# A change to a kernel

A Trainium2 kernel in raw Bass. Each change is traced through the code before it is run; then its result is given, and at the end why.

## The inputs

From the reference program:

~~~python
D_MODEL = 1024
BATCH = 1
SEQ = 512
DEPTH = 2
RET_HEADS = 4
RET_QK_DIM = 128
RET_V_DIM = 256
RET_QK_W = RET_HEADS * RET_QK_DIM
RET_V_W = RET_HEADS * RET_V_DIM
RET_CHUNK = 128
ROPE_BASE = 10000.0
POOL_WINDOWS = (2, 4, 8, 16)
POOL_GROUPS = 4
POOL_GROUP_DIM = D_MODEL // 8
POOL_W = POOL_GROUPS * POOL_GROUP_DIM
N_BRANCH = 2
IN_W = 2 * RET_QK_W + 2 * RET_V_W + POOL_W + N_BRANCH * D_MODEL
IN_SPLITS = (RET_QK_W, 2 * RET_QK_W, 2 * RET_QK_W + RET_V_W, 2 * RET_QK_W + 2 * RET_V_W,
             2 * RET_QK_W + 2 * RET_V_W + POOL_W, 2 * RET_QK_W + 2 * RET_V_W + POOL_W + D_MODEL)
N_EXPERTS = 16
N_GROUPS = 4
EXPERTS_PER_GROUP = N_EXPERTS // N_GROUPS
TOP_K = 2
D_EXPERT = D_MODEL // 2
MOE_BLOCK = 256
EPS = 1e-6
kernel_name = "hybrid_retention_pool_grouped_moe_adaln"
_drawn_inputs = setup_inputs
def setup_inputs(seed: int = 0) -> dict:
    key = jax.random.key(seed)
    ks = jax.random.split(key, 20)
    f32 = jnp.float32
    nrm = lambda k, shape, sc: jax.random.normal(k, shape, f32) * sc
    return {
        "x": nrm(ks[0], (BATCH, SEQ, D_MODEL), 1.0),
        "c": nrm(ks[1], (BATCH, D_MODEL), 1.0),
        "w_ada": nrm(ks[2], (DEPTH, D_MODEL, 6 * D_MODEL), 0.5 * D_MODEL ** -0.5),
        "b_ada": nrm(ks[3], (DEPTH, 6 * D_MODEL), 0.02),
        "norm1_g": 1.0 + nrm(ks[4], (DEPTH, D_MODEL), 0.02),
        "norm2_g": 1.0 + nrm(ks[5], (DEPTH, D_MODEL), 0.02),
        "w_in": nrm(ks[6], (DEPTH, D_MODEL, IN_W), D_MODEL ** -0.5),
        "w_ret_o": nrm(ks[7], (DEPTH, RET_V_W, D_MODEL), RET_V_W ** -0.5),
        "pool_w": nrm(ks[8], (DEPTH, POOL_GROUPS, POOL_GROUP_DIM, POOL_GROUP_DIM), POOL_GROUP_DIM ** -0.5),
        "pool_scale": 1.0 + nrm(ks[9], (DEPTH, POOL_W), 0.1),
        "w_pool_o": nrm(ks[10], (DEPTH, POOL_W, D_MODEL), POOL_W ** -0.5),
        "w_out": nrm(ks[11], (DEPTH, D_MODEL, D_MODEL), D_MODEL ** -0.5),
        "w_router": nrm(ks[12], (D_MODEL, N_EXPERTS), D_MODEL ** -0.5),
        "b_router": nrm(ks[13], (N_EXPERTS,), 0.01),
        "w_e_gate": nrm(ks[14], (DEPTH, N_EXPERTS, D_MODEL, D_EXPERT), D_MODEL ** -0.5),
        "w_e_up": nrm(ks[15], (DEPTH, N_EXPERTS, D_MODEL, D_EXPERT), D_MODEL ** -0.5),
        "w_e_down": nrm(ks[16], (DEPTH, N_EXPERTS, D_EXPERT, D_MODEL), D_EXPERT ** -0.5),
        "final_g": 1.0 + nrm(ks[17], (D_MODEL,), 0.02),
    }
def setup_inputs(seed=0):
    import zlib
    import numpy as np
    out = dict(_drawn_inputs(seed))
    spreads = {}
    factors = {}
    for name, (base, spread) in spreads.items():
        noise = np.random.default_rng([zlib.crc32(name.encode()), seed]).standard_normal(out[name].shape)
        drawn = base * np.exp(spread * noise) if base else spread * noise
        out[name] = __import__('jax').numpy.asarray(drawn.astype(out[name].dtype))
    for name, factor in factors.items():
        out[name] = (out[name] * factor).astype(out[name].dtype)
    return out
~~~

## The kernel

This version passes the check below. Parts that the changes do not touch are left out, as marked.

~~~python
from contextlib import ExitStack
import numpy as np
import concourse.bass as bass
from concourse import mybir
F32 = mybir.dt.float32
F32R = mybir.dt.float32r
I32 = mybir.dt.int32
ALU = mybir.AluOpType
ACT = mybir.ActivationFunctionType
AX = mybir.AxisListType.X
P = 128
D = 1024
T = 512
DEPTH = 2
NT = T // P
HEADS = 4
DK = 128
DV = 256
WINDOWS = (2, 4, 8, 16)
NE = 16
NG = 4
EPS = 1e-6
CAP = 128
LEVELS = T // CAP
NOV = 2 * T // CAP - 1
NSLOT = (NE + NOV) * CAP
GROUPS = [("q", 4), ("k", 4), ("v0", 4), ("v1", 4), ("u", 4), ("g0", 4), ("g1", 4), ("ap0", 4), ("P0", 2),
# ... lines 28 to 33 left out
MIX = sum(n for _, n in GROUPS)
EXP = 12
PROD = MIX + EXP * NE
NADA = 12
ADA_PIECES = 4
RAW_SLOTS = 8
W_SLOTS = 4
PRE = 4 * ADA_PIECES
RAW_MIX = MIX + NADA * ADA_PIECES
# ... lines 43 to 53 left out
STREAM = layer_stream()
RAW_OF_W = {s[1]: r for r, s in enumerate(STREAM) if s[0] == "w"}
# ... lines 56 to 112 left out
def build(nc, w, x_in, c_in, consts, rotary, ada_rows, pool_w, pool_scale, final_g, out):
# ... lines 114 to 116 left out
    y_rows = nc.dram_tensor("y_rows", (NSLOT, D), F32, kind="Internal").ap()
    with ExitStack() as ctx:
        def sem(name):
            return ctx.enter_context(nc.semaphore(name))
        at = (nc.sbuf_base + 63) // 64 * 64
# ... lines 122 to 125 left out
        def sb(name, shape, dtype, offset):
            return nc.alloc_sbuf_tensor_at(name, shape, dtype, offset=offset)
# ... lines 128 to 130 left out
        hT_hi = sb("hT_hi", [P, 8, T], F32R, region(16))
        hT_lo = sb("hT_lo", [P, 8, T], F32R, region(16))
        A = region(32)
# ... lines 134 to 138 left out
        yT_lo = sb("yT_lo", [P, 8, T], F32R, A + 16384)
        xg = sb("xg", [P, 2, D], F32, A)
        xgT_hi = sb("xgT_hi", [P, 2, D], F32R, A + 8192)
        xgT_lo = sb("xgT_lo", [P, 2, D], F32R, A + 16384)
# ... lines 143 to 149 stand in the diff
        o_w = sb("o_w", [P, 1024], F32, A + 12288)
        o_sig = sb("o_sig", [P, 2, 256], F32, A + 16384)
        o_hid = sb("o_hid", [P, 512], F32, A + 18432)
        o_hidT = sb("o_hidT", [P, 4, P], F32, A + 20480)
        hot = sb("hot", [P, 2, NT, P], F32, A + 24576)
        B = region(16)
        y = sb("y", [P, NT, D], F32, B)
# ... lines 157 to 162 stand in the diff
        rope = sb("rope", [P, 2, NT, DK], F32, C)
        u = sb("u", [P, NT, 512], F32, C)
        mixT = sb("mixT", [P, 4, T], F32, C + 8192)
# ... lines 166 to 171 left out
        h_nat = sb("h_nat", [P, 2, D], F32, Dr)
        sig_ret = sb("sig_ret", [P, NT, 512], F32, Dr)
        shift_row = sb("shift_row", [P, D], F32, region(4))
        scale_row = sb("scale_row", [P, D], F32, region(4))
        gate_row = sb("gate_row", [P, D], F32, region(4))
# ... lines 177 to 179 left out
        tmp = sb("tmp", [P, 2, 512], F32, region(4))
        const = sb("const", [P, NCONST], F32, region((NCONST * 4 + 1023) // 1024))
        pw = sb("pw", [P, 4, P], F32, region(2))
        def small(name, n, dtype=F32):
            return sb(name, [P, n], dtype, region(((n * 4 + 63) // 64) * 64 / 1024))
        router_at = A + 8192
        def router_small(name, n):
            nonlocal router_at
            router_at += (n * 4 + 63) // 64 * 64
            return sb(name, [P, n], F32, router_at - (n * 4 + 63) // 64 * 64)
        pscale = small("pscale", 4)
        cond = small("cond", 8)
        cond_raw = small("cond_raw", 8)
        wr_hi = small("wr_hi", 8 * NE, F32R)
        wr_lo = small("wr_lo", 8 * NE, F32R)
        y_ss = small("y_ss", 16)
        y_std = small("y_std", 16)
        y_rs = small("y_rs", 16)
# ... lines 198 to 203 stand in the diff
        s4b = router_small("s4b", 16)
        rt = router_small("rt", 64)
        pairs = router_small("pairs", 96)
        r1 = router_small("r1", 4)
        top = router_small("top", 8)
        wts = small("wts", 8)
# ... lines 210 to 213 left out
        ovn = router_small("ovn", 16)
# ... lines 215 to 222 left out
        ov_base = small("ov_base", 1)
        slot_i = small("slot_i", 8, I32)
        idx = small("idx", 16, I32)
        ov_range = small("ov_range", 2, I32)
        ov_expert = small("ov_expert", NOV, I32)
        o_idx = small("o_idx", 1, I32)
        idx_next = small("idx_next", 2, I32)
        assert at <= 229344, at
        def k(name):
            o, n = CONST_AT[name]
            return const[:, o:o + n]
        ps = ctx.enter_context(nc.psum_tensor("ps", [P, 8, 512], F32))
        ident = k("ident")
# ... lines 236 to 238 left out
        w_used = sem("w_used")
# ... lines 240 to 243 left out
        unit_free = sem("unit_free")
# ... lines 245 to 249 left out
        x_std_ready = sem("x_std_ready")
        h_ready = sem("h_ready")
# ... lines 252 to 263 left out
        x_added = sem("x_added")
        x_final = sem("x_final")
        ada_mac = sem("ada_mac")
        ada_sum = sem("ada_sum")
        ada_row_ready = sem("ada_row_ready")
        ada_add_landed = sem("ada_add_landed")
        mod_stored = [sem(f"mod_stored{i}") for i in range(2)]
        x_saved = sem("x_saved")
        x_back = sem("x_back")
        rope_landed = sem("rope_landed")
        pw_landed = sem("pw_landed")
# ... lines 275 to 280 stand in the diff
        chosen_ready = sem("chosen_ready")
        pos_ready = sem("pos_ready")
        hot_ready = sem("hot_ready")
        idx_sum = sem("idx_sum")
        idx_ready = sem("idx_ready")
# ... lines 286 to 290 left out
        hid_ready = sem("hid_ready")
        hidT_ready = sem("hidT_ready")
# ... lines 293 to 300 stand in the diff
        ov_y = sem("ov_y")
        norm_done = sem("norm_done")
# ... lines 303 to 314 left out
        def unit_value(l, name, n):
            return l * NUNIT + (UNIT0[name] + n + 1)
        OV_STEPS = 22
        FILLS = 16 * -(-NOV * CAP // T)
        def apart(eng):
            eng.sem_inc(steps, 1)
# ... lines 321 to 327 left out
        def overflow_blocks(eng, l):
            apart(eng)
            start = eng.value_load(ov_range[0:1, 0:1], min_val=0, max_val=DEPTH * NOV)
            count = eng.value_load(ov_range[0:1, 1:2], min_val=0, max_val=NOV)
            return start, count
# ... lines 333 to 339 stand in the diff
            act.activation(cond[:], cond_raw[:], ACT.Sigmoid).then_inc(cond_sig, 1)
            def hi(l, q, r):
# ... lines 342 to 352 stand in the diff
                act.activation(dst, ps[:, bank].rearrange("p (a b) -> p a b", a=4) if len(dst.shape) == 3 else ps[:, bank],
                               ACT.Copy, scale=scale).then_inc(unit_hi, 1)
            def transposed_hi(l, name, dst, tiles, quads):
                n = 0
                for t in tiles:
                    for j in quads:
                        unit_hi_half(l, name, n, dst[:, 4 * j:4 * j + 4, t * P:(t + 1) * P])
                        n += 1
            def retention_head(l, h):
                for n in range(3):
                    i = 3 * h + n
                    act.wait_ge(kv_used, l * 12 + (i + 1 + 2))
                    act.activation(state[:, n], kv_sum[:, n], ACT.Copy, scale=GAMMA_C[h]).then_inc(state_ready, 1)
                for n in range(NT):
                    act.wait_ge(y_read, l * 16 + (4 * h + n + 1 + 2))
                    act.activation(y_sq[:], y[:, n, h * DV:(h + 1) * DV], ACT.Square,
                                   accum_out=y_ss[:, 4 * h + n:4 * h + n + 1])
# ... lines 370 to 373 left out
            def head_deviations(l, pair):
                act.activation(y_std[:, 8 * pair:8 * pair + 8], y_ss[:, 8 * pair:8 * pair + 8], ACT.Sqrt,
                               bias=k("eps"), scale=1.0 / DV).then_inc(y_std_ready, 1)
# ... lines 377 to 381 left out
            def read_group(l, g):
                name = NAMES[g]
                for t in range(NT):
                    if name in ("v0", "v1"):
                        half = int(name[1])
# ... lines 387 to 424 left out
            def expert(l, e, odd, last):
                E = l * NE + e
                q0 = l * PROD + e * EXP
# ... lines 428 to 436 left out
                def hidT(half):
                    act.wait_ge(hidT_ready, E * 2 + (half + 1))
                    act.activation(hidT_hi[:, 256 * half:256 * half + 256], ps[:, 6 + half, 0:256],
                                   ACT.Copy).then_inc(hidT_hi_ready, 1)
# ... lines 441 to 452 left out
                if not last:
                    hi_e(12)
                    hi_e(13)
# ... lines 456 to 476 stand in the diff
                        if LAST[NAMES[g]] == q:
                            read_group(l, g)
# ... lines 479 to 489 stand in the diff
                apart(act)
                with act.Fori(0, NE // 2 - 1) as j:
                    expert(l, j * 2, 0, False)
# ... lines 493 to 499 stand in the diff
                    with act.Fori(0, count) as slot:
                        b = slot + before
                        act.wait_ge(ov_step, b * OV_STEPS + 13)
                        for half in range(2):
# ... lines 504 to 518 stand in the diff
            v.sem_inc(y_read, 2)
            v.sem_inc(gated, 2)
# ... lines 521 to 528 left out
            v.sem_inc(x_final, NT)
            def lo(l, q, r):
                v.wait_ge(w_hi_ready, l * PROD + (q + 1))
                v.tensor_tensor(w_lo[:, q % W_SLOTS], raw[:, r % RAW_SLOTS], w_hi[:, q % W_SLOTS],
                                ALU.subtract).then_inc(raw_used, 1)
# ... lines 534 to 547 left out
            def ada_finish(a_all, scale):
# ... lines 549 to 554 left out
                one.then_inc(ada_row_ready, 1)
            for a in range(4):
# ... lines 557 to 559 left out
                             4 * a)
# ... lines 561 to 576 stand in the diff
                    if t >= 1:
                        for j in range(2):
                            unit_lo_half(l, name, 2 * (t - 1) + j, hT_hi, hT_lo, t - 1, j)
                for j in range(2):
                    unit_lo_half(l, name, 2 * (NT - 1) + j, hT_hi, hT_lo, NT - 1, j)
            def unit_lo_half(l, name, n, dst_hi, dst_lo, t, j):
# ... lines 583 to 585 left out
                v.tensor_tensor(dst_lo[where], ps[:, bank].rearrange("p (a b) -> p a b", a=4), dst_hi[where],
                                ALU.subtract).then_inc(unit_free, 1)
            def acc_wait(l, g, t):
                if t < 3:
                    v.wait_ge(acc_ready, l * (3 * NGROUP) + (3 * g + t + 1))
                else:
                    v.wait_ge(w_used, w_done(l, LAST[NAMES[g]]))
# ... lines 593 to 719 left out
            def route_tokens(l):
                lg3 = lg[:].rearrange("p (t e) -> p t e", e=NE)
# ... lines 722 to 733 left out
                def tt(dst, a, b, op):
                    one = v.tensor_tensor(dst, a, b, op)
                    v.drain()
                    return one
                def first_largest(dst3, src3, biggest, n, rev):
                    tt(dst3, src3, wide(biggest, n), ALU.is_equal)
                    tt(dst3, dst3, rev.unsqueeze(1).broadcast_to([P, NT, n]), ALU.mult)
                    v.tensor_reduce(r1[:], dst3, AX, ALU.max)
# ... lines 742 to 748 stand in the diff
                v.tensor_tensor(lg3, lg3, wide(r1[:]), ALU.subtract).then_inc(max_off, 1)
                v.wait_ge(exp_done, l + 1)
                v.tensor_reduce(r1[:], pr3, AX, ALU.add)
# ... lines 752 to 776 left out
                v.tensor_tensor(chosen[:], hot1[:], hot2[:], ALU.add).then_inc(chosen_ready, 1)
# ... lines 778 to 781 left out
                v.tensor_tensor(wts[:, 0:4], top[:, 0:4], r1[:], ALU.mult)
                v.tensor_tensor(wts[:, 4:8], top[:, 4:8], r1[:], ALU.mult)
# ... lines 784 to 796 stand in the diff
                    v.drain()
                for j in range(2):
# ... lines 799 to 804 stand in the diff
                v.drain()
# ... lines 806 to 830 left out
                tt(rt3, rt3, k("ecap").unsqueeze(1).broadcast_to([P, NT, NE]), ALU.add)
                tt(pos3, rt3, pos3, ALU.add)
                for j in range(2):
# ... lines 834 to 844 stand in the diff
                    cols = slice(512 * j, 512 * j + 512)
                    v.tensor_tensor(xgT_lo[:, slot, cols], ps[:, 4 + j], xgT_hi[:, slot, cols],
                                    ALU.subtract).then_inc(xgT_lo_ready, 1)
            def expert(l, e, odd, last):
                E = l * NE + e
                q0 = l * PROD + e * EXP
                def lo_e(n):
                    r = 12 * odd + n
                    v.wait_ge(w_hi_ready, q0 + (MIX + n + 1))
                    v.tensor_tensor(w_lo[:, n % W_SLOTS], raw[:, r % RAW_SLOTS], w_hi[:, n % W_SLOTS],
                                    ALU.subtract).then_inc(raw_used, 1)
                def hidden(half):
                    v.wait_ge(act_sig, E * 2 + (half + 1))
# ... lines 858 to 860 left out
                    v.tensor_tensor(hid[:, 256 * half:256 * half + 256], s, ps[:, half, 256:512],
                                    ALU.mult).then_inc(hid_ready, 1)
                def hidT(half):
                    v.wait_ge(hidT_hi_ready, E * 2 + (half + 1))
                    cols = slice(256 * half, 256 * half + 256)
# ... lines 866 to 879 left out
                if not last:
                    lo_e(12)
                    lo_e(13)
# ... lines 883 to 892 stand in the diff
                        if LAST[NAMES[g]] == q:
                            read_group(l, g)
                            misc(l, NAMES[g])
# ... lines 896 to 906 stand in the diff
                    expert(l, j * 2 + 1, 1, False)
                expert(l, NE - 2, 0, False)
                expert(l, NE - 1, 1, True)
                before, count = overflow_blocks(v, l)
                with v.If(count > 0):
                    v.wait_ge(w_used, l * PROD + (PROD + W_SLOTS))
                    apart(v)
                    with v.Fori(0, count) as slot:
# ... lines 915 to 920 left out
                        v.tensor_scalar(ov_base[:], ov_base[:], float(CAP), None, ALU.add).then_inc(ov_step, 1)
                        v.wait_ge(ov_step, b * OV_STEPS + 2)
                        v.tensor_copy(o_idx[:], ps[:, 6, 0:1]).then_inc(ov_step, 1)
                        v.wait_ge(ov_step, b * OV_STEPS + 4)
                        v.tensor_copy(o_xT[:, 0:4], ps[:, 4].rearrange("p (a b) -> p a b", a=4))
                        v.tensor_copy(o_xT[:, 4:8], ps[:, 5].rearrange("p (a b) -> p a b", a=4)).then_inc(ov_step, 1)
                        v.wait_ge(ov_step, b * OV_STEPS + 14)
# ... lines 928 to 930 left out
                        for half in range(2):
                            one = v.tensor_tensor(o_hid[:, 256 * half:256 * half + 256], o_sig[:, half],
                                                  ps[:, half, 256:512], ALU.mult)
                        one.then_inc(ov_step, 1)
# ... lines 935 to 959 stand in the diff
        def _(pe):
            pe.sem_inc(w_used, W_SLOTS)
            pe.sem_inc(xgT_ready, 2)
            pe.wait_ge(consts_landed, 16)
            def three_passes(dst, a_hi, a_lo, b_hi, b_lo, start, stop):
                pe.matmul(dst, a_lo, b_hi, start=start, stop=False)
                pe.matmul(dst, a_hi, b_lo, start=False, stop=False)
                return pe.matmul(dst, a_hi, b_hi, start=False, stop=stop)
            def group(l, g):
# ... lines 969 to 974 left out
                for j in range(n):
# ... lines 976 to 978 left out
                    for t in range(NT):
                        if j == 0:
                            pe.wait_ge(acc_free, l * (4 * NGROUP) + (4 * g + t + 1))
                        for i in range(2):
                            cols = slice(t * P, (t + 1) * P)
                            w_cols = slice(512 * i, 512 * i + 512)
                            mm = three_passes(ps[:, t], left_hi[:, 2 * j + i, cols], left_lo[:, 2 * j + i, cols],
                                              w_hi[:, s, w_cols], w_lo[:, s, w_cols],
                                              j == 0 and i == 0, j == n - 1 and i == 1)
                        if j == n - 1 and t < 3:
                            mm.then_inc(acc_ready, 1)
                    mm.then_inc(w_used, 1)
            def unit(l, name, n):
                pe.wait_ge(unit_free, l * NUNIT + (UNIT0[name] + n + 1))
                return ps[:, 4 + (UNIT0[name] + n) % 2]
            def units_done(l, name):
                n = UNITS[name]
                pe.wait_ge(unit_free, l * NUNIT + (UNIT0[name] + n + 2))
            def transposes(l, name, n, src):
                bank = unit(l, name, n)
# ... lines 999 to 1010 stand in the diff
                        cols = slice(n * P, (n + 1) * P)
                        one = pe.matmul(ps[:, 4 + h % 2, cols], kT[:, h, cols], qT[:, h, cols], start=True, stop=True)
# ... lines 1013 to 1099 left out
            def expert(l, e, odd, last):
                E = l * NE + e
                q0 = l * PROD + e * EXP
# ... lines 1103 to 1105 left out
                def gate_up(n):
                    half, j = n // 4, n % 4
# ... lines 1108 to 1110 left out
                    for i in range(2):
                        a = slice((2 * j + i) * P, (2 * j + i + 1) * P)
                        b = slice(512 * i, 512 * i + 512)
                        mm = three_passes(ps[:, half], xgT_hi[:, odd, a], xgT_lo[:, odd, a], w_hi[:, n % W_SLOTS, b],
                                          w_lo[:, n % W_SLOTS, b], j == 0 and i == 0, j == 3 and i == 1)
                    mm.then_inc(w_used, 1)
                def down(n):
# ... lines 1118 to 1123 left out
                    for i in range(2):
                        a = slice(j * P, (j + 1) * P)
                        b = slice(512 * i, 512 * i + 512)
                        mm = three_passes(ps[:, 2 + i], hidT_hi[:, a], hidT_lo[:, a], w_hi[:, n % W_SLOTS, b],
                                          w_lo[:, n % W_SLOTS, b], j == 0, j == 3)
                    mm.then_inc(w_used, 1)
                def hidden_transposes(half):
                    pe.wait_ge(hid_ready, E * 2 + (half + 1))
# ... lines 1132 to 1146 left out
                down(11)
            for a in range(4):
# ... lines 1149 to 1171 stand in the diff
                                  chosen[:, NE * s:NE * s + NE], start=s == 0, stop=s == t)
                for s in range(NT):
# ... lines 1174 to 1180 left out
                one.then_inc(idx_sum, 1)
                pe.wait_ge(acc_free, acc_value(l, NGROUP - 1, NT - 1))
                gathered_transposes(l * NE, 0)
                apart(pe)
                with pe.Fori(0, NE // 2 - 1) as j:
                    expert(l, j * 2, 0, False)
# ... lines 1187 to 1192 stand in the diff
                    apart(pe)
                    with pe.Fori(0, count) as slot:
                        b = slot + before
                        pe.wait_ge(ov_step, b * OV_STEPS + 1)
                        for n in range(8):
                            one = pe.matmul(ps[:, 6, 0:1], o_hot[:, n], k("tokid")[:, n % NT:n % NT + 1], start=n == 0, stop=n == 7)
                        one.then_inc(ov_step, 1)
                        pe.wait_ge(ov_x, b * 16 + 16)
                        pe.wait_ge(ov_step, b * OV_STEPS + 3)
                        for i in range(8):
                            one = pe.transpose(ps[:, 4 + i // 4, (i % 4) * P:(i % 4 + 1) * P], o_x[:, i * P:(i + 1) * P], ident)
                        one.then_inc(ov_step, 1)
                        pe.wait_ge(ov_step, b * OV_STEPS + 5)
                        for n in range(EXP):
                            if n == 8:
                                pe.wait_ge(ov_step, b * OV_STEPS + 15)
# ... lines 1209 to 1213 left out
                            for i in range(2):
                                piece = o_w[:, 512 * i:512 * i + 512]
                                if n < 8:
                                    mm = pe.matmul(ps[:, n // 4], o_xT[:, 2 * (n % 4) + i], piece,
                                                   start=n % 4 == 0 and i == 0, stop=n % 4 == 3 and i == 1)
                                else:
                                    mm = pe.matmul(ps[:, 2 + i], o_hidT[:, n - 8], piece, start=n == 8, stop=n == 11)
# ... lines 1221 to 1223 left out
        def _(pool):
# ... lines 1225 to 1233 left out
            for a in range(4):
                if a:
                    pool.wait_ge(ada_row_ready, a)
# ... lines 1237 to 1239 left out
            def broadcast_rows(dst, first, semaphore):
                src = mod[bass.ds(first, 2)].rearrange("a n -> (a n)").unsqueeze(0).broadcast_to([P, D])
                pool.dma_start(dst[:], src).then_inc(semaphore, 16)
            def expert(l, e, odd, last):
                E = l * NE + e
                if not last:
# ... lines 1246 to 1249 left out
                    pool.indirect_dma_start(xg[:, 1 - odd], None, h_rows,
                                            bass.IndirectOffsetOnAxis(ap=idx_next[:, 1 - odd:2 - odd], axis=0)
                                            ).then_inc(gathered[1 - odd], 16)
                pool.wait_ge(y_copied, E + 2)
# ... lines 1254 to 1266 stand in the diff
                pool.wait_ge(h_ready, l * 8 + 4)
                pool.wait_ge(x_saved, l * 16 + 16)
                apart(pool)
# ... lines 1270 to 1275 left out
                for a in range(NADA):
                    a_all = l * NADA + (4 + a)
                    pool.wait_ge(ada_row_ready, a_all)
# ... lines 1279 to 1281 left out
                    if a == 1:
                        for p in range(2):
                            pool.wait_ge(mod_stored[p], l * 96 + 48)
                        apart(pool)
                        broadcast_rows(gate_row, l * NADA + 4, gate_landed)
                    if a == 5:
                        for p in range(2):
                            pool.wait_ge(mod_stored[p], l * 96 + 80)
# ... lines 1290 to 1295 left out
                pool.wait_ge(x_added, l * 8 + 8)
                for p in range(2):
                    pool.wait_ge(mod_stored[p], l * 96 + 96)
                apart(pool)
                broadcast_rows(gate_row, l * NADA + 10, gate_landed)
                for t in range(NT):
# ... lines 1302 to 1307 stand in the diff
                apart(pool)
                pool.indirect_dma_start(xg[:, 0], None, h_rows, bass.IndirectOffsetOnAxis(ap=idx[:, 0:1], axis=0)
# ... lines 1310 to 1315 left out
                expert(l, NE - 1, 1, True)
                for p in range(2):
# ... lines 1318 to 1323 stand in the diff
                    with pool.Fori(0, count) as slot:
                        b = slot + before
                        e = pool.value_load(ov_expert[0:1, bass.ds(slot, 1)], min_val=0, max_val=NE - 1)
                        pool.wait_ge(ov_step, b * OV_STEPS + 3)
# ... lines 1328 to 1330 left out
                        for n in range(EXP):
                            pool.wait_ge(ov_step, b * OV_STEPS + (5 + n if n < 8 else 17 + n - 8))
# ... lines 1333 to 1335 left out
                        pool.wait_ge(ov_step, b * OV_STEPS + OV_STEPS)
                        apart(pool)
                        pool.dma_start(y_rows[bass.ds(slot * CAP + NE * CAP, CAP)], o_y[0:CAP]).then_inc(ov_y, 16)
                        pool.wait_ge(ov_y, b * 16 + 16)
# ... lines 1340 to 1352 stand in the diff
                apart(pool)
                pool.dma_start(out[t * P:(t + 1) * P], x[:, t]).then_inc(out_stored, 16)
            pool.wait_ge(out_stored, 16 * NT)
            for p in range(2):
                pool.wait_ge(mod_stored[p], 8 * (4 + DEPTH * NADA))
def weight_stream(w_ada, w_in, w_ret_o, w_pool_o, w_out, w_gate, w_up, w_down):
# ... lines 1359 to 1367 left out
    for l in range(DEPTH):
# ... lines 1369 to 1380 left out
        for e in range(NE):
            for half in range(2):
                cols = slice(256 * half, 256 * half + 256)
# ... lines 1384 to 1433 left out
~~~

## The check

Each version is built for the chip and then run in the instruction-level simulator with its race detector on. The run must end, and the outputs must be finite and agree with the reference within bounds. A version can fail by a data race, a semaphore race, a deadlock, NaN or inf, wrong values, a read of memory that it has not written, or a refusal by the build. The simulator fills memory that was never written with NaN and refuses most reads of bytes that still belong to an earlier tile.

## Change 1, to the kernel above

~~~diff
--- before.py
+++ after.py
@@ -143,7 +143,7 @@
         hid = sb("hid", [P, 512], F32, A + 24576)
         hidT_hi = sb("hidT_hi", [P, 512], F32R, A + 26624)
         hidT_lo = sb("hidT_lo", [P, 512], F32R, A + 28672)
-        y_pair = sb("y_pair", [P, 2, 2, D], F32, A)
+        y_pair = sb("y_pair", [P, NT, 2, D], F32, A)
         o_hot = sb("o_hot", [P, 8, P], F32, A)
         o_x = sb("o_x", [P, D], F32, A + 4096)
         o_xT = sb("o_xT", [P, 8, P], F32, A + 8192)
@@ -157,6 +157,7 @@
         ypT_hi = sb("ypT_hi", [P, 4, T], F32R, B)
         ypT_lo = sb("ypT_lo", [P, 4, T], F32R, B + 8192)
         y_out = sb("y_out", [P, 2, D], F32, B)
+        squares = sb("squares", [P, D], F32, B)
         o_y = sb("o_y", [P, D], F32, B + 8192)
         C = region(16)
         x = sb("x", [P, NT, D], F32, C)
@@ -198,6 +199,7 @@
         x_ss = small("x_ss", 4)
         x_std = small("x_std", 4)
         x_rs = small("x_rs", 4)
+        lgT = router_small("lgT", T)
         lg = router_small("lg", 64)
         probs = router_small("probs", 64)
         s4 = router_small("s4", 16)
@@ -275,6 +277,8 @@
         norm_rows = sem("norm_rows")
         gate_landed = sem("gate_landed")
         row_stored = [sem(f"row_stored{i}") for i in range(2)]
+        logitsT_ready = sem("logitsT_ready")
+        logitsT_copied = sem("logitsT_copied")
         logits_ready = sem("logits_ready")
         max_off = sem("max_off")
         exp_done = sem("exp_done")
@@ -293,8 +297,8 @@
         hidT_hi_ready = sem("hidT_hi_ready")
         hidT_lo_ready = sem("hidT_lo_ready")
         y_copied = sem("y_copied")
-        pair_in = [[sem(f"pair_in{i}{j}") for j in range(2)] for i in range(2)]
-        pair_scaled = sem("pair_scaled")
+        slots_ready = sem("slots_ready")
+        pair_in = [sem(f"pair_in{i}") for i in range(NT)]
         ov_step = sem("ov_step")
         ov_w = sem("ov_w")
         ov_x = sem("ov_x")
@@ -333,7 +337,6 @@
         @block.scalar
         def _(act):
             act.sem_inc(state_ready, 3)
-            act.sem_inc(y_copied, 1)
             act.wait_ge(consts_landed, 16)
             act.activation(wr_hi[:], k("wr"), ACT.Copy).then_inc(wr_hi_ready, 1)
             act.wait_ge(c_landed, 16)
@@ -342,11 +345,11 @@
                 act.wait_ge(landed[r % RAW_SLOTS], land_value(l, r))
                 act.wait_ge(w_used, l * PROD + (q + 1))
                 act.activation(w_hi[:, q % W_SLOTS], raw[:, r % RAW_SLOTS], ACT.Copy).then_inc(w_hi_ready, 1)
-            def row_deviations(l, which):
-                for t in range(NT):
-                    act.activation(h_nat[:, t % 2], x[:, t], ACT.Square, accum_out=x_ss[:, t:t + 1])
-                    act.drain()
-                act.activation(x_std[:], x_ss[:], ACT.Sqrt, bias=k("eps"), scale=1.0 / D).then_inc(x_std_ready, 1)
+            def row_deviations(t):
+                act.activation(squares[:], x[:, t], ACT.Square, accum_out=x_ss[:, t:t + 1])
+                act.drain()
+                act.activation(x_std[:, t:t + 1], x_ss[:, t:t + 1], ACT.Sqrt, bias=k("eps"),
+                               scale=1.0 / D).then_inc(x_std_ready, 1)
             def unit_hi_half(l, name, n, dst, scale=1.0):
                 act.wait_ge(unit_ready, unit_value(l, name, n))
                 bank = 4 + (UNIT0[name] + n) % 2
@@ -456,21 +459,17 @@
                     gathered_hi(E + 1, 1 - odd)
                     hi_e(14)
                     hi_e(15)
-                act.wait_ge(w_used, q0 + (MIX + EXP + W_SLOTS))
-                act.wait_ge(row_stored[odd], l * 160 + (e - odd) * 8 + 32)
-                for half in range(2):
-                    one = act.activation(y_out[:, odd, 512 * half:512 * half + 512], ps[:, 2 + half], ACT.Copy)
-                one.then_inc(y_copied, 1)
             def gathered_hi(E, slot):
                 for j in range(2):
                     act.wait_ge(xgT_ready, E * 2 + (j + 1 + 2))
                     act.activation(xgT_hi[:, slot, 512 * j:512 * j + 512], ps[:, 4 + j], ACT.Copy).then_inc(xgT_hi_ready, 1)
+            for q in range(W_SLOTS):
+                hi(0, q, RAW_OF_W[q])
             apart(act)
             with act.Fori(0, DEPTH) as l:
-                for q in range(W_SLOTS):
-                    hi(l, q, RAW_OF_W[q])
-                act.wait_ge(x_final, l * NT + NT)
-                row_deviations(l, 0)
+                for t in range(NT):
+                    act.wait_ge(x_final, l * NT + (t + 1))
+                    row_deviations(t)
                 transposed_hi(l, "h1", hT_hi, range(NT), range(2))
                 for q in range(MIX):
                     for g in range(NGROUP):
@@ -479,11 +478,14 @@
                             misc(l, NAMES[g])
                     if q + W_SLOTS < MIX:
                         hi(l, q + W_SLOTS, RAW_OF_W[q + W_SLOTS])
+                for t in range(NT):
+                    act.wait_ge(x_added, l * 8 + (4 + t + 1))
+                    row_deviations(t)
+                transposed_hi(l, "h2", hT_hi, range(NT), range(2))
+                act.wait_ge(logitsT_ready, l + 1)
+                act.activation(lgT[0:NE], ps[0:NE, 6], ACT.Copy).then_inc(logitsT_copied, 1)
                 for q in range(W_SLOTS):
                     hi(l, MIX + q, RAW_MIX + q)
-                act.wait_ge(x_added, l * 8 + 8)
-                row_deviations(l, 1)
-                transposed_hi(l, "h2", hT_hi, range(NT), range(2))
                 act.wait_ge(max_off, l + 1)
                 act.activation(probs[:], lg[:], ACT.Exp).then_inc(exp_done, 1)
                 gathered_hi(l * NE, 0)
@@ -493,7 +495,7 @@
                     expert(l, j * 2 + 1, 1, False)
                 expert(l, NE - 2, 0, False)
                 expert(l, NE - 1, 1, True)
-                act.wait_ge(idx_ready, l + 1)
+                act.wait_ge(slots_ready, l + 1)
                 before, count = overflow_blocks(act, l)
                 with act.If(count > 0):
                     apart(act)
@@ -504,15 +506,17 @@
                             one = act.activation(o_sig[:, half], ps[:, half, 0:256], ACT.Sigmoid)
                         one.then_inc(ov_step, 1)
                 act.nop()
-                for t in range(NT):
-                    act.wait_ge(pair_in[t % 2][0], l * 32 + 16 * (t // 2 + 1))
-                    act.activation(y_pair[:, t % 2, 0], y_pair[:, t % 2, 0], ACT.Copy,
-                                   scale=wts[:, t:t + 1]).then_inc(pair_scaled, 1)
-            act.wait_ge(x_final, DEPTH * NT + NT)
-            row_deviations(0, 0)
+                with act.If(l < DEPTH - 1):
+                    for q in range(W_SLOTS):
+                        hi(l + 1, q, RAW_OF_W[q])
+                act.nop()
+            for t in range(NT):
+                act.wait_ge(x_final, DEPTH * NT + (t + 1))
+                row_deviations(t)
         @block.vector
         def _(v):
             v.sem_inc(raw_used, RAW_SLOTS)
+            v.sem_inc(y_copied, 1)
             v.sem_inc(acc_free, 4)
             v.sem_inc(unit_free, 2)
             v.sem_inc(kv_used, 2)
@@ -561,16 +565,18 @@
                 if a:
                     v.wait_ge(mod_stored[(a - 1) % 2], 16 * ((a - 1) // 2 + 1))
                 ada_finish(a, a >= 2)
+            def inverse_deviation(before, t):
+                v.wait_ge(x_std_ready, before + (t + 1))
+                v.reciprocal(x_rs[:, t:t + 1], x_std[:, t:t + 1])
+                v.drain()
             def modulated_norm(l, which, name):
-                v.wait_ge(x_std_ready, l * 2 + (which + 1))
-                v.reciprocal(x_rs[:], x_std[:])
-                v.drain()
                 v.wait_ge(norm_rows, l * 64 + 32 * (which + 1))
                 for t in range(NT):
                     if t >= 2:
                         v.wait_ge(unit_ready, unit_value(l, name, 2 * (t - 2) + 1))
                         if which == 1:
                             v.wait_ge(row_stored[t % 2], l * 160 + 16)
+                    inverse_deviation(l * 8 + 4 * which, t)
                     v.scalar_tensor_tensor(h_nat[:, t % 2], x[:, t], x_rs[:, t:t + 1], scale_row[:], ALU.mult, ALU.mult)
                     v.drain()
                     v.tensor_tensor(h_nat[:, t % 2], h_nat[:, t % 2], shift_row[:], ALU.add).then_inc(h_ready, 1)
@@ -742,7 +748,7 @@
                     v.drain()
                     tt(dst3, dst3, wide(r1[:], n), ALU.is_equal)
                 v.wait_ge(logits_ready, l + 1)
-                tt(lg3, ps[:, 6, 0:64].rearrange("p (t e) -> p t e", e=NE),
+                tt(lg3, ps[:, 7, 0:64].rearrange("p (t e) -> p t e", e=NE),
                    k("br").unsqueeze(1).broadcast_to([P, NT, NE]), ALU.add)
                 v.tensor_reduce(r1[:], lg3, AX, ALU.max)
                 v.drain()
@@ -784,13 +790,11 @@
                 for j in range(2):
                     v.tensor_tensor(hotid[:, 64 * j:64 * j + 64].rearrange("p (t e) -> p t e", e=NE), hots[j],
                                     wide(k("tokid")), ALU.mult)
+                for q in range(W_SLOTS):
+                    lo(l, MIX + q, RAW_MIX + q)
                 v.wait_ge(pos_ready, l + 1)
                 v.tensor_copy(pos[:], ps[:, 7, 0:64])
-                v.tensor_scalar(ovn[:], ps[:, 7, 64:80], float(CAP), None, ALU.is_gt)
-                v.drain()
-                for level in range(2, LEVELS):
-                    v.scalar_tensor_tensor(ovn[:], ps[:, 7, 64:80], float(level * CAP), ovn[:], ALU.is_gt, ALU.add)
-                    v.drain()
+                v.drain()
                 for j in range(2):
                     tt(rt3, hots[j], pos3, ALU.mult)
                     v.tensor_reduce(posk[:, 4 * j:4 * j + 4], rt3, AX, ALU.add)
@@ -799,6 +803,13 @@
                     for t in range(NT):
                         one = v.tensor_scalar(hot[:, j, t], k("iota"), posk[:, 4 * j + t:4 * j + t + 1], None, ALU.is_equal)
                 one.then_inc(hot_ready, 1)
+                v.wait_ge(idx_sum, l + 1)
+                v.tensor_copy(idx[:], ps[:, 6, 64:80]).then_inc(idx_ready, 1)
+                v.tensor_scalar(ovn[:], ps[:, 7, 64:80], float(CAP), None, ALU.is_gt)
+                v.drain()
+                for level in range(2, LEVELS):
+                    v.scalar_tensor_tensor(ovn[:], ps[:, 7, 64:80], float(level * CAP), ovn[:], ALU.is_gt, ALU.add)
+                    v.drain()
                 v.memset(ovc[:, 0:16], 0.0)
                 v.memset(ovd[:, 0:16], 0.0)
                 v.tensor_copy(ovc[:, 16:32], ovn[:])
@@ -834,11 +845,10 @@
                     tt(rt3, hots[j], pos3, ALU.mult)
                     v.tensor_reduce(slotf[:, 4 * j:4 * j + 4], rt3, AX, ALU.add)
                     v.drain()
+                v.memset(ov_base[:], float(NE * CAP))
                 v.tensor_copy(slot_i[:], slotf[:])
-                v.memset(ov_base[:], float(NE * CAP))
-                v.drain()
-                v.wait_ge(idx_sum, l + 1)
-                v.tensor_copy(idx[:], ps[:, 6, 64:80]).then_inc(idx_ready, 1)
+                v.drain()
+                v.sem_inc(slots_ready, 1)
             def gathered_lo(E, slot):
                 for j in range(2):
                     v.wait_ge(xgT_hi_ready, E * 2 + (j + 1))
@@ -883,10 +893,16 @@
                     gathered_lo(E + 1, 1 - odd)
                     lo_e(14)
                     lo_e(15)
+                v.wait_ge(w_used, q0 + (MIX + EXP + W_SLOTS))
+                v.wait_ge(row_stored[odd], l * 160 + (e - odd) * 8 + 32)
+                for half in range(2):
+                    cols = slice(512 * half, 512 * half + 512)
+                    one = v.tensor_tensor(y_out[:, odd, cols], ps[:, 2 + half], gate_row[:, cols], ALU.mult)
+                one.then_inc(y_copied, 1)
+            for q in range(W_SLOTS):
+                lo(0, q, RAW_OF_W[q])
             apart(v)
             with v.Fori(0, DEPTH) as l:
-                for q in range(W_SLOTS):
-                    lo(l, q, RAW_OF_W[q])
                 modulated_norm(l, 0, "h1")
                 for q in range(MIX):
                     for g in range(NGROUP):
@@ -896,11 +912,10 @@
                             ada_step(l, g)
                     if q + W_SLOTS < MIX:
                         lo(l, q + W_SLOTS, RAW_OF_W[q + W_SLOTS])
-                for q in range(W_SLOTS):
-                    lo(l, MIX + q, RAW_MIX + q)
                 modulated_norm(l, 1, "h2")
                 route_tokens(l)
                 gathered_lo(l * NE, 0)
+                v.wait_ge(gate_landed, l * 32 + 32)
                 apart(v)
                 with v.Fori(0, NE // 2 - 1) as j:
                     expert(l, j * 2, 0, False)
@@ -935,25 +950,23 @@
                         v.wait_ge(ov_step, b * OV_STEPS + 16)
                         v.tensor_copy(o_hidT[:], ps[:, 6].rearrange("p (a b) -> p a b", a=4)).then_inc(ov_step, 1)
                         v.wait_ge(ov_step, b * OV_STEPS + 21)
-                        v.tensor_copy(o_y[:, 0:512], ps[:, 2])
-                        v.tensor_copy(o_y[:, 512:1024], ps[:, 3]).then_inc(ov_step, 1)
+                        v.tensor_tensor(o_y[:, 0:512], ps[:, 2], gate_row[:, 0:512], ALU.mult)
+                        v.tensor_tensor(o_y[:, 512:1024], ps[:, 3], gate_row[:, 512:1024], ALU.mult).then_inc(ov_step, 1)
                         v.drain()
                 v.nop()
-                v.wait_ge(gate_landed, l * 32 + 32)
+                with v.If(l < DEPTH - 1):
+                    for q in range(W_SLOTS):
+                        lo(l + 1, q, RAW_OF_W[q])
+                v.nop()
                 for t in range(NT):
-                    v.wait_ge(pair_in[t % 2][1], l * 32 + 16 * (t // 2 + 1))
-                    v.wait_ge(pair_scaled, l * NT + (t + 1))
-                    s = y_pair[:, t % 2, 0]
-                    v.scalar_tensor_tensor(s, y_pair[:, t % 2, 1], wts[:, 4 + t:5 + t], s, ALU.mult, ALU.add)
+                    v.wait_ge(pair_in[t], l * 32 + 32)
+                    v.scalar_tensor_tensor(x[:, t], y_pair[:, t, 0], wts[:, t:t + 1], x[:, t], ALU.mult, ALU.add)
                     v.drain()
-                    v.tensor_tensor(s, s, gate_row[:], ALU.mult)
-                    v.drain()
-                    v.tensor_tensor(x[:, t], x[:, t], s, ALU.add).then_inc(x_final, 1)
-            v.wait_ge(x_std_ready, DEPTH * 2 + 1)
-            v.reciprocal(x_rs[:], x_std[:])
-            v.drain()
-            v.wait_ge(norm_rows, DEPTH * 64 + 16)
+                    v.scalar_tensor_tensor(x[:, t], y_pair[:, t, 1], wts[:, 4 + t:5 + t], x[:, t], ALU.mult,
+                                           ALU.add).then_inc(x_final, 1)
+            v.wait_ge(norm_rows, DEPTH * 64 + 48)
             for t in range(NT):
+                inverse_deviation(DEPTH * 8, t)
                 v.scalar_tensor_tensor(x[:, t], x[:, t], x_rs[:, t:t + 1], scale_row[:], ALU.mult,
                                        ALU.mult).then_inc(norm_done, 1)
         @block.tensor
@@ -999,12 +1012,10 @@
                 for i in range(4):
                     one = pe.transpose(bank[:, i * P:(i + 1) * P], src[:, i * P:(i + 1) * P], ident)
                 one.then_inc(unit_ready, 1)
-            def norm_transposes(l, which, name):
-                for t in range(NT):
-                    pe.wait_ge(h_ready, l * 8 + (4 * which + t + 1))
-                    for j in range(2):
-                        transposes(l, name, 2 * t + j, h_nat[:, t % 2, 512 * j:512 * j + 512])
-                units_done(l, name)
+            def norm_transposes(l, which, name, t):
+                pe.wait_ge(h_ready, l * 8 + (4 * which + t + 1))
+                for j in range(2):
+                    transposes(l, name, 2 * t + j, h_nat[:, t % 2, 512 * j:512 * j + 512])
             def retention_pair(l, h0):
                 def score(h):
                     for n in range(NT):
@@ -1149,23 +1160,32 @@
                 ada_reduce(a)
             apart(pe)
             with pe.Fori(0, DEPTH) as l:
-                norm_transposes(l, 0, "h1")
+                for t in range(NT):
+                    norm_transposes(l, 0, "h1", t)
+                units_done(l, "h1")
                 pe.wait_ge(y_copied, l * NE + 1)
                 for g in range(NGROUP):
                     group(l, g)
                     misc(l, NAMES[g])
                     if 1 <= g <= NADA:
                         ada_reduce(l * NADA + (4 + g - 1))
-                norm_transposes(l, 1, "h2")
+                for half in range(2):
+                    for t in ((0, 1, 2), (3,))[half]:
+                        norm_transposes(l, 1, "h2", t)
+                    pe.wait_ge(unit_free, unit_value(l, "h2", 4 * half + 3) + 2)
+                    cols = slice(256 * half, 256 * half + 256)
+                    for i in range(8):
+                        e = slice(NE * i, NE * i + NE)
+                        mm = three_passes(ps[0:NE, 6, cols], wr_hi[:, e], wr_lo[:, e], hT_hi[:, i, cols], hT_lo[:, i, cols],
+                                          i == 0, i == 7)
+                mm.then_inc(logitsT_ready, 1)
+                pe.wait_ge(logitsT_copied, l + 1)
+                pe.wait_ge(ada_row_ready, l * NADA + (4 + NADA))
                 for t in range(NT):
-                    for i in range(8):
-                        cols = slice(t * P, (t + 1) * P)
-                        e = slice(NE * i, NE * i + NE)
-                        mm = three_passes(ps[:, 6, NE * t:NE * t + NE], hT_hi[:, i, cols], hT_lo[:, i, cols],
-                                          wr_hi[:, e], wr_lo[:, e], i == 0, i == 7)
-                mm.then_inc(logits_ready, 1)
+                    one = pe.matmul(ps[:, 7, NE * t:NE * t + NE], lgT[0:NE, t * P:(t + 1) * P], ident[0:NE, 0:NE],
+                                    start=True, stop=True)
+                one.then_inc(logits_ready, 1)
                 pe.wait_ge(chosen_ready, l + 1)
-                pe.wait_ge(ada_row_ready, l * NADA + (4 + NADA))
                 for t in range(NT):
                     for s in range(t + 1):
                         pe.matmul(ps[:, 7, NE * t:NE * t + NE], k("ones") if s < t else k("before"),
@@ -1187,6 +1207,7 @@
                     expert(l, j * 2 + 1, 1, False)
                 expert(l, NE - 2, 0, False)
                 expert(l, NE - 1, 1, True)
+                pe.wait_ge(slots_ready, l + 1)
                 before, count = overflow_blocks(pe, l)
                 with pe.If(count > 0):
                     pe.wait_ge(y_copied, l * NE + (NE + 1))
@@ -1254,13 +1275,13 @@
                 apart(pool)
                 pool.dma_start(y_rows[bass.ds(e * CAP, CAP)], y_out[0:CAP, odd]).then_inc(row_stored[odd], 16)
             apart(pool)
+            for p in range(2):
+                pool.wait_ge(mod_stored[p], 32)
+            broadcast_rows(shift_row, 0, norm_rows)
+            broadcast_rows(scale_row, 2, norm_rows)
             with pool.Fori(0, DEPTH) as l:
                 pool.wait_ge(x_final, l * NT + NT)
-                for p in range(2):
-                    pool.wait_ge(mod_stored[p], l * 96 + 32)
                 apart(pool)
-                broadcast_rows(shift_row, l * NADA, norm_rows)
-                broadcast_rows(scale_row, l * NADA + 2, norm_rows)
                 pool.dma_start(x_state, x[:].rearrange("p t d -> p (t d)")).then_inc(x_saved, 16)
                 pool.dma_start(pw[:].rearrange("p g d -> p (g d)"), pool_w[bass.ds(l, 1)].rearrange("o p n -> (o p) n")).then_inc(pw_landed, 16)
                 pool.dma_start(pscale[:], pool_scale[bass.ds(l, 1)].rearrange("o p n -> (o p) n")).then_inc(pw_landed, 16)
@@ -1302,6 +1323,8 @@
                     pool.wait_ge(h_ready, l * 8 + (4 + t + 1))
                     apart(pool)
                     pool.dma_start(h_rows[t * P:(t + 1) * P], h_nat[:, t % 2]).then_inc(row_stored[t % 2], 16)
+                broadcast_rows(shift_row, l * NADA + NADA, norm_rows)
+                broadcast_rows(scale_row, l * NADA + (NADA + 2), norm_rows)
                 for p in range(2):
                     pool.wait_ge(row_stored[p], l * 160 + 32)
                 pool.wait_ge(idx_ready, l + 1)
@@ -1318,6 +1341,7 @@
                     pool.wait_ge(row_stored[p], l * 160 + 160)
                 pool.wait_ge(y_filled, l * FILLS + FILLS)
                 apart(pool)
+                pool.wait_ge(slots_ready, l + 1)
                 before, count = overflow_blocks(pool, l)
                 with pool.If(count > 0):
                     apart(pool)
@@ -1340,13 +1364,11 @@
                 apart(pool)
                 pool.nop()
                 for t in range(NT):
-                    if t >= 2:
-                        pool.wait_ge(x_final, l * NT + (NT + t - 1))
-                    apart(pool)
                     for j in range(2):
-                        pool.indirect_dma_start(y_pair[:, t % 2, j], None, y_rows,
+                        pool.indirect_dma_start(y_pair[:, t, j], None, y_rows,
                                                 bass.IndirectOffsetOnAxis(ap=slot_i[:, 4 * j + t:4 * j + t + 1], axis=0)
-                                                ).then_inc(pair_in[t % 2][j], 16)
+                                                ).then_inc(pair_in[t], 16)
+            pool.wait_ge(norm_rows, DEPTH * 64 + 32)
             pool.dma_start(scale_row[:], final_g.broadcast_to([P, D])).then_inc(norm_rows, 16)
             for t in range(NT):
                 pool.wait_ge(norm_done, t + 1)
~~~

### Trace

1. The hunks, in order.
- `y_pair` grows from 16 to 32 KiB at A.
- New `squares` takes 4 KiB at B.
- New `lgT`, a `router_small` of 2048 bytes, comes first in the list at A+8192.
- New semaphores are `logitsT_ready`, `logitsT_copied` and `slots_ready`. `pair_in` becomes one per tile, and `pair_scaled` goes.
- ACT: per-tile `row_deviations`, the `y_out` copy removed, `hi` prefetch moved across the layer edge, `lgT` copy from bank 6.
- DVE: `y_copied` seed, per-tile `inverse_deviation`, logits read from bank 7, `idx_ready` moved ahead of the overflow arithmetic, `slots_ready` at the end, `y_out` scaled by `gate_row`, shorter final sum.
- PE: transposed logits in bank 6, then back into bank 7. `slots_ready` wait.
- Pool: `shift_row` and `scale_row` broadcasts before the loop and, in each layer, after the `h_rows` stores. All eight pair gathers issued together.

2. `squares` on B. Does ACT overwrite `y_out` while a store reads it? Layer 1 waits `x_final` 5, which needs `pair_in`, and those gathers are issued after `row_stored` 160. In the second norm, `x_added` comes from the last mixer group. A later `y_out[:, 0]` write follows DVE's `x_std_ready` wait. No conflict shows in the printed lines.

3. `x_std_ready` counts: 4 for the first norm and 4 for the second, so 8 a layer. `inverse_deviation(l * 8 + 4 * which, t)` waits for 1..4, 5..8, then 9 onwards. The final norm waits for 17..20. These agree.

4. Transposed logits. `unit_value(l, "h2", 3) + 2` with a seed of 2 means units 0..3 are finished, hence tokens 0..255. The second wait covers unit 7. Output `ps[0:NE, 6, cols]` is 16 x 256 fp32, within one bank. The second half's `start` clears accumulate bits of the bank but not data, as the Trainium skill's PSUM page says, and the first half is already complete. ACT copies after `logitsT_ready`. PE waits for `logitsT_copied` before the identity matmuls, with K=16 operands both starting at partition 0. Bank 7 is entered after the `ada_row_ready` wait. DVE reads bank 7 before raising `chosen_ready`, and PE overwrites it only after that. This closes.

5. Weight prefetch. Layer 0's first four `hi`/`lo` now run before the loop, and layer 1's at the end of layer 0. The guard `l < DEPTH - 1` runs them for l=0 only, giving one set per layer. On DVE, `lo(l, MIX + q, ...)` waits for `w_hi_ready`. ACT issues those `hi` before waiting for `max_off`, and nothing they need depends on DVE's later routing. No cycle appears.

6. `norm_rows` counts. Pre-loop gives 32, the second norm of layer 0 makes 64, the next layer's rows make 96. Layer 1 takes it to 128 and 160. DVE waits for 32, 64, 96, 128. Pool waits for 160, then adds 16 to make 176 = `DEPTH * 64 + 48`. Counts agree.

7. Which DRAM rows do the new broadcasts read? `l * NADA + NADA` at l=0 gives rows 12, 13, and `NADA + 2` gives 14, 15. The mod stores alternate over two semaphores, 16 each. Rows 0..15 are complete at 8 x 16 = 128 on each; the removed wait, `l * 96 + 32` at l=1, was exactly 128. The last printed `mod_stored` wait ahead of the broadcasts is `l * 96 + 96`, which covers rows 0..11 only.

8. Could another path order rows 12..15? Pool waits for `h_ready` from DVE. The prologue shows DVE waiting for the store of row a-1 before finishing row a; if `ada_step` does likewise, its lines being left out, rows 12..14 are covered. Row 15 is finished last, at a=11. Its store is issued by Pool and `mod_stored` has no printed wait for its completion before `scale_row` reads it. The DMA page states that a DMA reading what an earlier one wrote must wait on that completion semaphore, even on one queue. So the read of row 15 is unordered with its write. Lines 1290 to 1295 are left out, but they stand before the 96 wait, whose smaller value suggests no 128 wait there.

9. Early `idx_ready`. DVE now runs:
`v.tensor_copy(idx[:], ps[:, 6, 64:80]).then_inc(idx_ready, 1)`
and only then `ovn`, `ovc`, `ovd`, the `rt3` additions and the `slotf` reductions. Pool waits for `idx_ready`, then gathers `xg[:, 0]`. PE transposes it into banks 4 and 5. ACT's `gathered_hi(l * NE, 0)` waits only for `xgT_ready` and writes `xgT_hi[:, 0]`.

10. Do those bytes overlap? `xgT_hi` starts at A+8192, and slot 0 is 4096 bytes. Router offsets from A+8192: `lgT` 0..2047, `lg` 2048..2303, `probs` ..2559, `s4` ..2623, `s4b` ..2687, `rt` 2688..2943, `pairs` ..3327, `r1` ..3391, `top` ..3455. The j=1 half covers 2048..4095, thus all of `rt`. The definition of `rt3` is left out, but its name and use with the 64-wide shape point to `rt`.

11. Does anything delay ACT until DVE has finished? After `idx_ready` DVE still runs `tt(rt3, rt3, k("ecap")...)`, `tt(pos3, rt3, pos3, ...)`, and `tt(rt3, hots[j], pos3, ...)` with the reductions into `slotf`. ACT's waits are `max_off` (earlier) and `xgT_ready`. PE's printed wait there is `acc_free` for the mixer's last group, then comes `gathered_transposes`, whose lines are left out and unchanged. `slots_ready` is waited for by ACT, PE and Pool only after all sixteen experts. Before the change, `idx_ready` was the last routing operation and protected this overlay. Now the ACT write and the DVE reads and writes of `rt` have no edge between them.

12. Remaining places. The 32 KiB `y_pair` ends at A+32768, so it fills region A exactly; gathers follow all row stores and any overflow store. `pair_in[t]` gets two DMAs per layer, and waiting for 32 and 64 needs both in full. `gate_landed` reaches 32 before experts use `gate_row`. `y_copied` keeps seed 1 from DVE. The DVE multiplies take one PSUM and one SBUF input, and GpSimd has no PSUM operand. `slots_ready` follows a DVE drain, which the PSUM page accepts as a completion point.

13. Ranking. The first certain unordered access in program order is Pool's `scale_row` broadcast of mod row 15 against its still unawaited store. Shortly after comes ACT's `xgT_hi[:, 0]` write over router scratch that DVE still uses. Either may also corrupt numbers, but both are data races and the detector should report one first. The main doubt is the left-out waits in `gathered_transposes` and the Pool loop.

Verdict before the run: it fails with a data race (chance of passing: 7 in 100).

### Result

The version read memory that it had not written, or went out of bounds.

~~~text
RuntimeError: Attempt to read data for sbuf tensor rt_117 (id: 74) accessed memory that's potentially conflicting with
  - xgT_hi_61 (line 127, 
~~~

## Trying a fix

Steps 9 to 11 found it: `rt_117` is the router scratch read, `xgT_hi_61` the overlapping tensor; the message is cut after "line 127". ACT needs `slots_ready` before `gathered_hi(l * NE, 0)`, which keeps `idx_ready` early. Steps 7 and 8's missing `mod_stored` wait is mended too.

~~~diff
--- before.py
+++ after.py
@@ -489,4 +489,5 @@
                 act.wait_ge(max_off, l + 1)
                 act.activation(probs[:], lg[:], ACT.Exp).then_inc(exp_done, 1)
+                act.wait_ge(slots_ready, l + 1)
                 gathered_hi(l * NE, 0)
                 apart(act)
@@ -1324,4 +1325,7 @@
                     apart(pool)
                     pool.dma_start(h_rows[t * P:(t + 1) * P], h_nat[:, t % 2]).then_inc(row_stored[t % 2], 16)
+                for p in range(2):
+                    pool.wait_ge(mod_stored[p], l * 96 + 128)
+                apart(pool)
                 broadcast_rows(shift_row, l * NADA + NADA, norm_rows)
                 broadcast_rows(scale_row, l * NADA + (NADA + 2), norm_rows)
~~~

DVE raises `slots_ready` after its last `rt3` use and a drain, and its routing needs only `exp_done` from ACT, already raised, so the new wait closes no printed cycle. The `mod_stored` counts reach 128 and 224, the latter equal to the final wait. The risk is a left-out store of the last row that is issued later than Pool's new wait, or a further hidden race between reused regions. A pass is likelier than not. Chance of passing: 77 in 100.

The patched version passed the check.

The run confirms that the two hunks together pass; it was not run on a chip. The wait for `slots_ready` cures the fault but gives up part of the overlap: ACT's first `xgT_hi` copy waits for the overflow arithmetic, while gather and transposes may still start early. "its routing needs only `exp_done` from ACT" is false: `lo(l, MIX + q, ...)` waits for `w_hi_ready`, which ACT raises earlier. The `mod_stored` hunk, untested alone, is not proven needed.

## Why change 1 failed

The deciding rule is that bytes shared by two buffers need an edge from the last use of the one to the first write of the other. It rests on the printed offsets and waits and on the two names in the message; the definition of `rt3` and the body of `gathered_transposes` are left out. Before the change, `idx_ready` was the last routing step, and Pool's gather waited for it, so it protected the shared bytes through the gather, PE's transposes and `xgT_ready`. The change raises it before DVE's last uses of `rt3`. A chip would be exposed too: the Trainium skill's architecture page calls unsynced concurrent access to the same memory a real hazard.

The trace in hindsight. Steps 9 to 11 reached the true pair and bytes; step 13 chose the wrong class. It said "both are data races and the detector should report one first". The stated check also refuses a read of bytes that still belong to an earlier tile, and the message reports a refused read, not a race.

Step 13 also called the broadcast of mod row 15 "the first certain unordered access". Step 8 had only shown that no printed wait on `mod_stored` covers it, so "certain" was unearned, and so was step 8's own "So the read of row 15 is unordered with its write". Step 8 also said of row 15 that its store "is issued by Pool", but no printed line shows which engine issues the mod stores. The patched version adds a wait for that store, and its pass does not show whether left-out lines already ordered it.

Step 12 overstated the PSUM page: it says to put the increment on a drain instruction, whereas the code has `v.drain()` followed by a separate `v.sem_inc(slots_ready, 1)`.

To carry over. When a semaphore increment moves earlier on its engine, list what that engine still reads and writes after it, and compare those bytes with every overlaid buffer that the waiters, or the engines that in turn wait for them, go on to fill. Where they overlap, look for another edge that orders the last use before the fill. If the overlay can be refilled before a late read, weigh the checker's refused read as well as the race.
